# A change to a kernel

A Trainium2 kernel in raw Bass. Each change is traced through the code before it is run; then its result is given, and at the end why.

## The inputs

From the reference program:

~~~python
D_MODEL = 2048
BATCH = 1
SEQ = 512
DEPTH = 1
GRID_W = 64
ROPE_THETA = 10000.0
Q_BLOCK = 128
RMS_EPS = 1e-6
MLA_HEADS = 8
MLA_Q_RANK = 512
MLA_KV_RANK = 256
MLA_NOPE_DIM = 128
MLA_ROPE_DIM = 64
MLA_V_DIM = 128
GQA_HEADS = 8
GQA_KV_HEADS = 2
GQA_HEAD_DIM = 128
GQA_GROUP = GQA_HEADS // GQA_KV_HEADS
N_EXPERTS = 16
EC_CAPACITY = 2
EXPERT_FF = 1024
IN_WIDTHS = (
    MLA_Q_RANK,
    MLA_KV_RANK,
    MLA_ROPE_DIM,
    GQA_HEADS * GQA_HEAD_DIM,
    GQA_KV_HEADS * GQA_HEAD_DIM,
    GQA_KV_HEADS * GQA_HEAD_DIM,
    D_MODEL,
    D_MODEL,
)
IN_COLS = sum(IN_WIDTHS)
IN_SPLITS = tuple(int(s) for s in np.cumsum(IN_WIDTHS)[:-1])
kernel_name = "hybrid_mla_gqa_axial_ec_moe_encoder"
_drawn_inputs = setup_inputs
def setup_inputs(seed: int = 0) -> dict:
    key = jax.random.key(seed)
    ks = jax.random.split(key, 24)
    f32 = jnp.float32
    L = DEPTH
    def w(k, shape, fan_in):
        return jax.random.normal(k, shape, f32) * (fan_in ** -0.5)
    def gain(k, shape):
        return 1.0 + 0.02 * jax.random.normal(k, shape, f32)
    return {
        "x": jax.random.normal(ks[0], (BATCH, SEQ, D_MODEL), f32),
        "c": jax.random.normal(ks[1], (BATCH, D_MODEL), f32),
        "w_ada": w(ks[2], (L, D_MODEL, 6 * D_MODEL), D_MODEL),
        "b_ada": 0.02 * jax.random.normal(ks[3], (L, 6 * D_MODEL), f32),
        "g_mix": gain(ks[4], (L, D_MODEL)),
        "w_in": w(ks[5], (L, D_MODEL, IN_COLS), D_MODEL),
        "g_cq": gain(ks[6], (L, MLA_Q_RANK)),
        "g_ckv": gain(ks[7], (L, MLA_KV_RANK)),
        "w_uq": w(ks[8], (L, MLA_Q_RANK, MLA_HEADS * (MLA_NOPE_DIM + MLA_ROPE_DIM)), MLA_Q_RANK),
        "w_ukv": w(ks[9], (L, MLA_KV_RANK, MLA_HEADS * (MLA_NOPE_DIM + MLA_V_DIM)), MLA_KV_RANK),
        "g_qn": gain(ks[10], (L, GQA_HEAD_DIM)),
        "g_kn": gain(ks[11], (L, GQA_HEAD_DIM)),
        "w_br_a": w(ks[12], (L, MLA_HEADS * MLA_V_DIM, D_MODEL), MLA_HEADS * MLA_V_DIM),
        "w_br_b": w(ks[13], (L, GQA_HEADS * GQA_HEAD_DIM, D_MODEL), GQA_HEADS * GQA_HEAD_DIM),
        "w_out": w(ks[14], (L, D_MODEL, D_MODEL), D_MODEL),
        "g_ffn": gain(ks[15], (L, D_MODEL)),
        "w_router": w(ks[16], (L, D_MODEL, N_EXPERTS), D_MODEL),
        "w_e_gate": w(ks[17], (L, N_EXPERTS, D_MODEL, EXPERT_FF), D_MODEL),
        "w_e_up": w(ks[18], (L, N_EXPERTS, D_MODEL, EXPERT_FF), D_MODEL),
        "w_e_down": w(ks[19], (L, N_EXPERTS, EXPERT_FF, D_MODEL), EXPERT_FF),
        "g_final": gain(ks[20], (D_MODEL,)),
    }
def setup_inputs(seed=0):
    import zlib
    import numpy as np
    out = dict(_drawn_inputs(seed))
    spreads = {}
    factors = {'g_mix': 6.085,
     'g_cq': 8.0,
     'g_ckv': 8.0,
     'g_qn': 8.0,
     'g_kn': 7.905,
     'g_ffn': 2.917,
     'g_final': 2.875}
    for name, (base, spread) in spreads.items():
        noise = np.random.default_rng([zlib.crc32(name.encode()), seed]).standard_normal(out[name].shape)
        drawn = base * np.exp(spread * noise) if base else spread * noise
        out[name] = __import__('jax').numpy.asarray(drawn.astype(out[name].dtype))
    for name, factor in factors.items():
        out[name] = (out[name] * factor).astype(out[name].dtype)
    return out
~~~

## The kernel

This version passes the check below. Parts that the changes do not touch are left out, as marked.

~~~python
import math
from contextlib import ExitStack
import numpy as np
import concourse.bass as bass
from concourse import mybir
P = 128
D = 2048
S = 512
T = S // P
KD = D // P
QR, KVR, ROPE, DH = 512, 256, 64, 128
HM, HG, KVG = 8, 8, 2
LAT = QR + KVR + ROPE
GQ = (HG + 2 * KVG) * DH
NE, FF = 16, 1024
CAP = 2 * S // NE
W = 512
# ... lines 18 to 34 left out
G_Z, G_GATE = 0, 20
G_BR = G_GATE + 32
G_OUT = G_BR + 32
G_EXP = G_OUT + 16
# ... lines 39 to 48 stand in the diff
C_KC, C_KS, C_GC, C_GS, C_TRI, C_END = 768, 896, 1024, 1280, 1536, 1664
def shape_constants():
    half = ROPE // 2
    freqs = (np.float32(10000.0) ** (-np.arange(half, dtype=np.float32) / np.float32(half))).astype(np.float32)
# ... lines 53 to 58 left out
    cc, sc = tables(t % 64)
# ... lines 60 to 72 left out
def encoder_block(nc, x, c, w_ada, b_ada, g_mix, w_in, g_cq, g_ckv, w_uq, w_ukv, g_qn, g_kn,
                  w_br_a, w_br_b, w_out, g_ffn, w_router, w_e_gate, w_e_up, w_e_down, g_final,
# ... lines 75 to 77 left out
    ds = bass.ds
# ... lines 79 to 84 left out
    w_bra_v = w_br_a[0].rearrange("(k p) n -> p k n", p=P)
    w_brb_v = w_br_b[0].rearrange("(k p) n -> p k n", p=P)
    w_out_v = w_out[0].rearrange("(k p) n -> p k n", p=P)
    w_router_v = w_router[0].rearrange("(k p j) n -> p k j n", p=P, j=ROWS)
# ... lines 89 to 95 stand in the diff
        KB = 1024
        sizes = {"ring": 48 * KB, "ada": 20 * KB, "A": 79 * KB, "B": 37 * KB, "C": 32 * KB, "small": 6 * KB + 512}
        arena_at = (nc.sbuf_base + 31) // 32 * 32
        ctx.enter_context(nc.sbuf_tensor("arena", [P, sum(sizes.values()) // 4], F32))
# ... lines 100 to 104 left out
        base["AB"], sizes["AB"] = base["A"], sizes["A"] + sizes["B"]
        def at(region, offset, name, shape, dt=F32):
            size = 4 * math.prod(shape[1:])
            assert offset + size <= sizes[region], (name, offset, size)
            return nc.alloc_sbuf_tensor_at(name, shape, dt, offset=base[region] + offset)
        stage = at("ring", 0, "stage", [P, NSTAGE, 2, W])
        w_hi = at("ring", 32 * KB, "w_hi", [P, NSPLIT, 2, W], F32R)
        w_lo = at("ring", 40 * KB, "w_lo", [P, NSPLIT, 2, W], F32R)
        ada_tile = at("ada", 0, "ada_tile", [P, NADA, ADA_W])
        ada_acc = at("ada", 16 * KB, "ada_acc", [P, ADA_W])
        sil32 = at("ada", 16 * KB, "sil32", [P, KD, 32])
        zeros = at("ada", 18 * KB, "zeros", [P, W])
# ... lines 117 to 120 left out
        wq = at("ada", 0, "wq", [P, 2, 4, 256])
        wkv = at("ada", 8 * KB, "wkv", [P, 2, 2, 256])
        qn_hi, qn_lo = at("ada", 12 * KB, "qn_hi", [P, S], F32R), at("ada", 14 * KB, "qn_lo", [P, S], F32R)
        qr_hi, qr_lo = at("ada", 16 * KB, "qr_hi", [P, S], F32R), at("ada", 18 * KB, "qr_lo", [P, S], F32R)
        gt_row = at("ada", 0, "gt_row", [P, D])
        sel = at("ada", 8 * KB, "sel", [P, T, 2, CAP])
        selT = at("ada", 10 * KB, "selT", [P, S], F32R)
        h2T = at("ada", 12 * KB, "h2T", [P, 2, S])
        w_rt = at("ada", 16 * KB, "w_rt", [P, KD, NE])
        tri = at("ada", 10 * KB, "tri", [P, P])
        over = at("ada", 10 * KB + 512, "over", [P, T, 2, NE])
        limits = at("ada", 11 * KB, "limits", [NE, 2, P])
        w_rta = at("ada", 18 * KB, "w_rta", [P, KD, NE])
        shiftT = at("ada", 17 * KB, "shiftT", [NE, P])
        shift_row = at("ada", 17 * KB + 512, "shift_row", [P, NE])
# ... lines 136 to 142 left out
        xgT = at("A", 0, "xgT", [P, KD, 2, CAP])
        heT = at("A", 8 * KB, "heT", [P, 8, P])
# ... lines 145 to 152 left out
        top_rev = at("A", 3 * KB + 256, "top_rev", [32, CAP])
        top_all = at("A", 3 * KB + 512, "top_all", [32, CAP])
        top_le = at("A", 3 * KB + 768, "top_le", [32, CAP])
# ... lines 156 to 165 stand in the diff
        def expert_slot(p, c):
            if not (isinstance(p, int) and p == 0):
                return (c + 8) % NSLOT
            return NSLOT + ONCE.index(c) if c in ONCE else in_ring(c) % NSLOT
        def expert_full(p, c):
            if not (isinstance(p, int) and p == 0):
                return e_full[expert_slot(p, c)], 16 * USES * p + 16 * ((c + 8) // NSLOT)
# ... lines 173 to 178 stand in the diff
        mT = at("B", 0, "mT", [P, KD, S])
        x1 = at("B", 5 * KB, "x1", [P, T, D])
        probs_g = at("B", 0, "probs_g", [P, T, S])
# ... lines 182 to 215 left out
        xn = at("C", 0, "xn", [P, T, D])
# ... lines 217 to 223 left out
        ident = small("ident", [P, P])
# ... lines 225 to 241 left out
        aff = small("aff", [P, T, 2 * NE])
        zcol = small("zcol", [P, T * NE])
        slots = small("slots", [P, T, NE + 2])
# ... lines 245 to 250 left out
        bank = [ctx.enter_context(nc.psum_tensor(f"bank{i}", [P, W], F32)) for i in range(8)]
# ... lines 252 to 282 left out
        diag_ready, row_done, row_ready = sem("diag_ready"), sem("row_done"), sem("row_ready")
# ... lines 284 to 290 left out
        e_full = [sem(f"e_full{i}") for i in range(NSLOT)]
        once_full = [sem(f"once_full{i}") for i in range(len(ONCE))]
        e_used = sem("e_used")
        sel_ready, selT_done, selT_ready, val_done, val_ready = sem("sel_ready"), sem("selT_done"), sem("selT_ready"), sem("val_done"), sem("val_ready")
        gather_done, xg_ready, sgm_ready, silu_ready, he_ready = (
            sem("gather_done"), sem("xg_ready"), sem("sgm_ready"), sem("silu_ready"), sem("he_ready"))
        tr_done, heT_ready = sem("tr_done"), sem("heT_ready")
        y32_ready, yhi_ready, ylo_ready = sem("y32_ready"), sem("yhi_ready"), sem("ylo_ready")
# ... lines 299 to 332 left out
        def _(sp):
            def load_chunk(n, c, src):
                sp.wait_ge(lo_ready, n + 1)
                width = src.shape[2]
                sp.dma_start(stage[:, c % NSTAGE, :, 0:width], src).then_inc(stage_full[c % NSTAGE], 16)
            def load_ada(m, k, r):
                sp.wait_ge(ada_done, m + 1)
                sp.dma_start(ada_tile[:, k % NADA, :], w_ada_v[:, k, ds(r * ADA_W, ADA_W)]).then_inc(ada_full[k % NADA], 16)
            for row, n, src in ((32, 16, c[0]), (0, 16, g_mix[0]), (16, 16, g_ffn[0]), (48, 4, g_cq[0]), (52, 2, g_ckv[0])):
                sp.dma_start(prow[row:row + n, :], src.rearrange("(k p) -> k p", p=P)).then_inc(rows_in, 16)
            sp.dma_start(brow[:, :], b_ada[0].rearrange("(k p) -> k p", p=P)).then_inc(rows_in, 16)
            sp.dma_start(ffn_rows[0:KG, :, :], g_ffn[0].rearrange("(k p j) -> k p j", p=P, j=ROWS)).then_inc(rows_in, 16)
            sp.dma_start(ffn_rows[KG:3 * KG, :, :], b_ada[0, 3 * D:5 * D].rearrange("(k p j) -> k p j", p=P, j=ROWS)).then_inc(rows_in, 16)
            sp.dma_start(ident[:, :], consts[:, C_ID:C_FOLD]).then_inc(rows_in, 16)
# ... lines 347 to 349 left out
            def load_scale(n):
                for _ in range(n):
# ... lines 352 to 356 left out
                    tile, full, _ = scale_slot(m)
                    sp.dma_start(tile.rearrange("p (k n) -> p k n", k=2), w_ada_v[:, k:k + 2, col:col + W]).then_inc(full, 16)
            def load_shift(n):
                for _ in range(n):
# ... lines 361 to 371 left out
                    i, full, _ = shift_slot(m)
                    sp.dma_start(sh_tiles[i], w_ada_v[:, m % KD, ADA_W * (m // KD):ADA_W * (m // KD + 1)]).then_inc(full, 16)
# ... lines 374 to 382 left out
            for dst, a, b in ((iota, C_IOTA, C_QTAB), (qtab, C_QTAB, C_KC)):
                sp.dma_start(dst[:, :], consts[:, a:b]).then_inc(consts_in, 16)
# ... lines 385 to 429 left out
            def load_tables():
                sp.wait_ge(cor_added, 8)
                for dst, a, b in ((rope_kc, C_KC, C_KS), (rope_ks, C_KS, C_GC)):
                    sp.dma_start(dst[:, :, :], consts[:, a:b].rearrange("p (t f) -> p t f", t=T)).then_inc(tab_in, 16)
                for dst, a, b in ((rope_gc, C_GC, C_GS), (rope_gs, C_GS, C_GS + 256)):
                    sp.dma_start(dst[:, :, :, :], consts[:, a:b].rearrange("p (t h f) -> p t h f", t=T, h=2)).then_inc(tab_in, 16)
                for dst, g in zip(g_qk, (g_qn, g_kn)):
                    sp.dma_start(dst[:, :, :, :].rearrange("p r x d -> p (r x d)"), g[0].partition_broadcast(P)).then_inc(tab_in, 16)
# ... lines 438 to 455 left out
            def head_weights(b, H):
                sp.dma_start(wq[:, b, :, 0:192], w_uq_v[:, :, ds(H * 192, 192)]).then_inc(hw_full[b], 16)
                sp.dma_start(wq[:, b, :, 192:224], w_uq_v[:, :, ds(H * 192 + 160, 32)]).then_inc(hw_full[b], 16)
                sp.dma_start(wq[:, b, :, 224:256], w_uq_v[:, :, ds(H * 192 + 128, 32)]).then_inc(hw_full[b], 16)
                sp.dma_start(wkv[:, b, :, :], w_ukv_v[:, :, ds(H * 256, 256)]).then_inc(hw_full[b], 16)
# ... lines 461 to 465 left out
            def load_gates(ab, j):
                sp.dma_start(sg_in[:, ab, :, :], sig_v[:, ds(KD * ab + 4 * j, 4), :]).then_inc(sg_full[ab], 16)
# ... lines 468 to 472 left out
            with sp.Fori(1, 4) as j:
                for c4 in range(4):
                    load_chunk(N_BR + 8 * j + c4, c4, w_bra_v[:, 2 * c4:2 * c4 + 2, ds(W * j, W)])
                sp.wait_ge(acc_free, G_BR + 8 * j)
                load_gates(0, j)
                for c4 in range(4):
                    load_chunk(N_BR + 8 * j + 4 + c4, 4 + c4, w_brb_v[:, 2 * c4:2 * c4 + 2, ds(W * j, W)])
# ... lines 480 to 483 left out
            sp.dma_start(w_rt[:, :, :].rearrange("p (k j) n -> p k j n", j=ROWS), w_router_v).then_inc(wr_in, 16)
            sp.dma_start(tri[:, :], consts[:, C_TRI:C_END]).then_inc(wr_in, 16)
            for t in range(T):
                sp.wait_ge(m_lo, min(KD, 4 * t + 7))
                sp.dma_start(x1[:, t, :], x_v[:, t, :]).then_inc(x1_in, 16)
# ... lines 489 to 508 stand in the diff
                elif cc == 4:
# ... lines 510 to 536 stand in the diff
                    sp.wait_ge(res_ready, 2 * t + half + 1)
                    sp.dma_start(out_v[:, t, half * 2 * W:(half + 1) * 2 * W], res[t][:, half * 2 * W:(half + 1) * 2 * W])\
                        .then_inc(stored, 16)
            sp.wait_ge(stored, 16 * 2 * T)
        @block.tensor
        def _(pe):
            mm = nc.tensor.matmul
            pe.sem_inc(chunk_used, NSPLIT)
            pe.wait_ge(rows_in, 16 * 9)
            nc.tensor.transpose(bank[5][:, 0:54], prow[:, :], ident[0:54, 0:54])
            nc.tensor.transpose(bank[5][:, 64:160], brow[:, :], ident[0:96, 0:96])
            for j in range(ROWS):
                last = nc.tensor.transpose(bank[5][:, 160 + 3 * KG * j:160 + 3 * KG * (j + 1)], ffn_rows[:, :, j], ident[0:3 * KG, 0:3 * KG])
            last.then_inc(cols_done, 1)
            def ada_columns(i, done, count, ada_acc=ada_acc, by_rows=False):
                ada_rows = ada_acc[:, :].rearrange("q (k p j) -> q k p j", p=P, j=ROWS)
                pe.wait_ge(done, count)
                pe.wait_ge(ada_col_ready, i + 1)
                for i in range(8):
                    piece = ada_rows[:, i // ROWS, :, i % ROWS] if by_rows else ada_acc[:, i * P:(i + 1) * P]
                    last = mm(bank[7][:, i:i + 1], piece, ones[:, 0:1], start=True, stop=True)
# ... lines 558 to 562 left out
            def dense_block(n0, g0, chunks, k0, act_hi, act_lo, weights_stationary, ready=None, ready_from=0, before=None, free_from=None):
                for cc in range(chunks):
# ... lines 565 to 570 left out
                    for b in range(4):
# ... lines 572 to 574 left out
                        for i, (a, w) in enumerate(passes):
                            if b == 0 and i == 2:
                                pe.wait_ge(lo_ready, n0 + cc + 1 + NSTAGE)
                            for kk in range(2):
                                first = cc == 0 and i == 0 and kk == 0
                                end = cc == chunks - 1 and i == 2 and kk == 1
# ... lines 581 to 589 left out
            def scale_unit(q, u):
# ... lines 591 to 593 left out
                for j in range(4):
                    tile, full, count = scale_slot(m + j // 2)
                    if j % 2 == 0:
                        pe.wait_ge(full, count)
# ... lines 598 to 604 left out
            def latent_chunk(n, between):
# ... lines 606 to 609 left out
                for b in range(4):
# ... lines 611 to 618 left out
                    for i, (a, w) in enumerate([(hT_hi, w_hi), (hT_lo, w_hi), (hT_hi, w_lo)]):
                        if b == 0 and i == 2:
                            pe.wait_ge(lo_ready, N_Z + n + 1 + NSTAGE)
                        for kk in range(2):
                            first = cc == 0 and i == 0 and kk == 0 and not (second and b != 2)
                            end = cc == 7 and i == 2 and kk == 1 and not (second and b < 2)
# ... lines 625 to 674 left out
            def correction_rows(cc):
                if cc == 0:
                    pe.wait_ge(cor_rows_ready, 2)
                    for half, b in ((0, 6), (1, 4)):
                        mm(bank[b][:, 0:HALF], ones[:, :], cor_rows[:, half, :], start=True, stop=True).then_inc(cor_done, 1)
# ... lines 680 to 737 left out
            def values_two(i):
                pe.wait_ge(hw_lo, weights_split(i) + 3)
                for t in range(T):
                    if t == 2:
                        pe.wait_ge(proj_lo, 4 * i + 2)
                    rows = slice(t * P, (t + 1) * P)
                    acc = bank[6 - t // 2][:, t % 2 * 256:t % 2 * 256 + 256]
# ... lines 745 to 781 left out
            def times_v(a, kt):
# ... lines 783 to 789 left out
                mm(bank[4][:, :], v, pT[:, kt % 2, :], start=kt == 0, stop=kt == 3).then_inc(pv_done, 1)
# ... lines 791 to 822 left out
            def gate_row(q, diag):
                pe.wait_ge(diag_ready, q + 1)
                mm(bank[5][:, :], ones[:, :], diag[:, :, :], start=True, stop=True).then_inc(row_done, 1)
# ... lines 826 to 881 left out
            pe.wait_ge(row_ready, 4)
# ... lines 883 to 888 left out
            mm(bank[7][:, 64:64 + NE], shiftT[:, :], ident[0:NE, 0:NE], start=True, stop=True).then_inc(shift_done, 1)
# ... lines 890 to 896 left out
            def keep_warm(n):
                for _ in range(n):
                    mm(bank[6][:, :], ones[:, :], x1[:, 0, 0:W], start=True, stop=True)
            pe.wait_ge(aff_ready, 1)
            for i in range(2):
                last = nc.tensor.transpose(bank[4][0:64, i * P:(i + 1) * P], aff[:, 2 * i:2 * i + 2, :], ident[:, :])
            last.then_inc(affT_done, 1)
            pe.wait_ge(acc_free, G_EXP + 4)
            for q in range(4):
                pe.wait_ge(diag_ready, 5 + q)
                mm(bank[q][:, :], ones[:, :], diag1[q][:, :, :], start=True, stop=True).then_inc(row_done, 1)
            pe.wait_ge(choice_ready, 1)
            keep_warm(2)
            for i in range(2):
                pe.wait_ge(choice_ready, i + 2)
                nc.tensor.transpose(bank[5 + 2 * i][:, 0:NE], limits[:, i, :], ident[0:NE, 0:NE]).then_inc(choice_done, 1)
            pe.wait_ge(choice_ready, 5)
            mm(bank[4][:, 0:P], tri[:, :], over[:, :, :, :], start=True, stop=False)
            for n in range(1, T):
                last = mm(bank[4][:, 2 * NE * n:P], ones[:, :], over[:, 0:T - n, :, :], start=False, stop=n == T - 1)
            last.then_inc(choice_done, 1)
            keep_warm(2)
            def gather(b, u):
                for i in range(4):
                    for t in range(T):
                        last = mm(bank[b][:, i * P:(i + 1) * P], xn[:, t, (4 * u + i) * P:(4 * u + i + 1) * P],
                                  sel[:, t, :, :], start=t == 0, stop=t == T - 1)
                last.then_inc(gather_done, 1)
# ... lines 925 to 933 stand in the diff
                pe.wait_ge(ylo_ready, 4 * p + jd + 1)
                for t in range(T):
                    if jd > 0:
                        pe.wait_ge(scat_added, 16 * p + 4 * (jd - 1) + t + 1)
# ... lines 938 to 1011 stand in the diff
                    pe.wait_ge(sel_ready, p + 2)
# ... lines 1013 to 1019 stand in the diff
                    last.then_inc(tr_done, 1)
                if not last_pair:
# ... lines 1022 to 1039 stand in the diff
            pe.wait_ge(xn2_ready, T)
            for g in range(2):
                gather_two(g)
            pe_pair(0, True, False)
            with pe.Fori(1, PAIRS - 1) as p:
                pe_pair(p, False, False)
            pe_pair(PAIRS - 1, False, True)
            pe.wait_ge(y32_ready, 4 * PAIRS)
            for t in range(T):
                pe.wait_ge(scat_added, 16 * (PAIRS - 1) + 8 + t + 1)
                mm(bank[4 + t][:, :], selT[:, t * P:(t + 1) * P].bitcast(F32), y32[3][:, :], start=True, stop=True).then_inc(scat_done, 1)
        @block.scalar
        def _(act):
# ... lines 1053 to 1115 left out
            def latent_squares(col, size, stat, first):
                for t in range(T):
                    act.wait_ge(act_seq, first + t)
# ... lines 1119 to 1148 left out
            def item_hi(i):
                dst, _, gain = transposition(i)
                act.wait_ge(pro_done, i + 1)
                src = bank[5 if i > QUERY[0] else 4 + i % 2][:, :]
                if gain is None:
                    A(dst, src, ACT.Copy).then_inc(pro_hi, 1)
                else:
                    A(dst, src, ACT.Copy, scale=gain).then_inc(pro_hi, 1)
# ... lines 1157 to 1170 left out
            def gate_block(j, first, last_block=False):
# ... lines 1172 to 1188 left out
                for b in range(4):
# ... lines 1190 to 1195 left out
                    act.dma_start(sig_v[:, ds(4 * j + b, 1), :], sig[:, b:b + 1, :]).then_inc(sig_out[b], 16)
# ... lines 1197 to 1285 left out
            def square_out(j, t):
# ... lines 1287 to 1289 left out
                A(junk3[:, :], x1[:, t, ds(W * j, W)], ACT.Square, accum_out=ssq2[:, t, ds(j, 1)]).then_inc(sq2_seq, 1)
# ... lines 1291 to 1308 left out
            def normalised(t):
                A(xn[:, t, :].rearrange("q (k j p) -> q k j p", j=ROWS, p=P), x1[:, t, :].rearrange("q (k p j) -> q k j p", p=P, j=ROWS),
# ... lines 1311 to 1313 left out
            A(aff[:, :, 0:NE], slots[:, :, 0:NE], ACT.Exp).then_inc(lexp_ready, 1)
# ... lines 1315 to 1317 left out
            act.wait_ge(x1_ready, 16)
            for q in range(4):
                act.wait_ge(row_done, 5 + q)
# ... lines 1321 to 1333 stand in the diff
                             scale=a1[:, k:k + 1], bias=modcol[:, 48 + k:49 + k])
                last.then_inc(xg_ready, 1)
            def y_round(p, jd):
                act.wait_ge(y32_ready, 4 * p + jd + 1)
# ... lines 1338 to 1340 left out
            def final_square(jd, t):
                act.wait_ge(scat_added, 16 * (PAIRS - 1) + 4 * jd + t + 1)
# ... lines 1343 to 1346 left out
                    final_square(jd, t)
            def final_std(t):
                act.wait_ge(std3_ready, t + 1)
# ... lines 1350 to 1361 stand in the diff
                A(selT[:, :], bank[4][:, :], ACT.Copy).then_inc(selT_ready, 1)
                if not last_pair:
                    tokens(p + 1, 0, 4)
                for j in range(2):
                    act.wait_ge(tr_done, 2 * p + j + 1)
                    A(heT[:, 4 * j:4 * j + 4, :], bank[6 + j][:, :].rearrange("p (f c) -> p f c", f=4), ACT.Copy)\
                        .then_inc(heT_ready, 1)
                if not last_pair:
                    for u in range(1, 4):
                        tokens(p + 1, u, 4 + u % 2)
                if last_pair:
# ... lines 1373 to 1375 left out
            with act.Fori(1, PAIRS - 1) as p:
                act_pair(p, False, False)
            act_pair(PAIRS - 1, False, True)
            final_squares(0)
            y_round(PAIRS - 1, 2)
# ... lines 1381 to 1389 left out
        def _(dve):
# ... lines 1391 to 1417 left out
            V.tensor_copy(pcol[:, 16:32].rearrange("p (k j) -> p k j", j=ROWS), ffn_cols[:, 0, :, :]).then_inc(cols_ready, 1)
            V.tensor_copy(bcol[:, 48:80].rearrange("p (s k j) -> p s k j", s=2, j=ROWS), ffn_cols[:, 1:3, :, :]).then_inc(cols_ready, 1)
# ... lines 1420 to 1423 left out
            V.tensor_copy(sil32[:, :, 0:1], siluc[:, :].unsqueeze(2)).then_inc(siluc_ready, 1)
# ... lines 1425 to 1436 left out
            def shift_steps(n):
                for _ in range(n):
# ... lines 1439 to 1441 left out
                    i, full, count = shift_slot(m)
                    dve.wait_ge(full, count)
# ... lines 1444 to 1460 left out
            def ada_finish(i, r):
                dve.wait_ge(ada_col_done, i + 2)
                V.tensor_tensor(modcol[:, ds(8 * r, 8)], bank[7][:, 0:8], bcol[:, ds(8 * r, 8)], ALU.add).then_inc(ada_col_ready, 1)
# ... lines 1464 to 1525 left out
            V.tensor_copy(sh32[:, :, 0:1], modcol[:, 0:KD].unsqueeze(2)).then_inc(sh32_ready, 1)
# ... lines 1527 to 1587 left out
            def item_lo(i):
                _, dst, gain = transposition(i)
                hi_part = transposition(i)[0].bitcast(F32)
                src = bank[5 if i > QUERY[0] else 4 + i % 2][:, :]
                dve.wait_ge(pro_hi, i + 1)
                if gain is None:
                    V.tensor_tensor(dst, src, hi_part, ALU.subtract).then_inc(pro_ready, 1)
                else:
                    V.scalar_tensor_tensor(dst, src, gain, hi_part, ALU.mult, ALU.subtract).then_inc(pro_ready, 1)
# ... lines 1597 to 1704 left out
            def gate_diag(col, dst):
                V.tensor_tensor(dst[:, :, :], ident[:, :].unsqueeze(1).broadcast_to([P, 4, P]),
                                modcol[:, ds(col, 4)].unsqueeze(2).broadcast_to([P, 4, P]), ALU.mult).then_inc(diag_ready, 1)
            def gate_row(q, j):
                dve.wait_ge(row_done, q + 1)
                V.tensor_copy(gt_row[:, ds(j * W, W)], bank[5][:, :]).then_inc(row_ready, 1)
# ... lines 1711 to 1713 left out
            def branch_block(j, last_block, first_lo=1):
                gate_diag(32 + 4 * j, diag0)
                for half in range(2):
# ... lines 1717 to 1726 left out
                    for b in range(4):
# ... lines 1728 to 1733 left out
                        else:
                            V.tensor_tensor(m_tmp[:, :].unsqueeze(1), prod, gate, ALU.mult).then_inc(acc_free, 1)
                            dve.wait_ge(acc_free, g0 + b + 5)
                            V.tensor_tensor(m_b, m_b, m_tmp[:, :].unsqueeze(1), ALU.add).then_inc(mT_ready, 1)
# ... lines 1738 to 1752 left out
            def add_out(j, n_next):
                for b in range(4):
                    wait_bank(dve, G_OUT // 4 + j, b, N_OUT + 8 * j + 8)
                    V.tensor_tensor(m_tmp[:, :], bank[b][:, :], gt_row[:, ds(W * j, W)], ALU.mult).then_inc(acc_free, 1)
                    dve.wait_ge(acc_free, G_OUT + 4 * j + b + 5)
                    V.tensor_tensor(x1[:, b, ds(W * j, W)], x1[:, b, ds(W * j, W)], m_tmp[:, :], ALU.add).then_inc(x1_ready, 1)
# ... lines 1759 to 1776 left out
            V.tensor_tensor(w_rta[:, :, :], w_rt[:, :, :], a1[:, :].unsqueeze(2).broadcast_to([P, KD, NE]), ALU.mult).then_inc(wrta_ready, 1)
# ... lines 1778 to 1809 left out
            src = affT[:, :]
            for i in range(CAP // 8):
                link(V.max(top[:, 8 * i:8 * i + 8], src))
                if i < CAP // 8 - 1:
                    link(V.match_replace(work[:, i % 2, :], top[:, 8 * i:8 * i + 8], src, -1.0))
                    src = work[:, i % 2, :]
# ... lines 1816 to 1845 left out
            def y_scaled(p, jd, chunks):
                dve.wait_ge(e_used, EC * p + chunks)
                V.scalar_tensor_tensor(y32[jd][:, :], bank[jd][:, :], val[:, 0:1], gt_row[:, jd * W:(jd + 1) * W],
                                       ALU.mult, ALU.mult).then_inc(y32_ready, 1)
# ... lines 1850 to 1860 left out
            def y_added(p):
                for jd in range(4):
                    y_scaled(p, jd, EC)
# ... lines 1864 to 1871 left out
            def dve_pair(p, first, last_pair):
                if not first:
# ... lines 1874 to 1877 left out
                dve.wait_ge(val_done, p + 1)
                V.tensor_copy(val[0:64, :], bank[5][0:64, 0:1])
                V.tensor_copy(val[64:128, :], bank[5][64:128, 1:2]).then_inc(val_ready, 1)
# ... lines 1881 to 1897 stand in the diff
                    y_scaled(p, 3, EC)
            select(0)
            dve_pair(0, True, False)
            with dve.Fori(1, PAIRS - 1) as p:
                dve_pair(p, False, False)
            dve_pair(PAIRS - 1, False, True)
# ... lines 1904 to 1906 left out
            def results(t):
                dve.wait_ge(rstd3_ready, t + 1)
                link(V.reciprocal(rstd[:, t:t + 1], ssq[:, 12 + t:13 + t]))
                for half in range(2):
                    cols = slice(half * 2 * W, (half + 1) * 2 * W)
                    V.scalar_tensor_tensor(res[t][:, cols], x1[:, t, cols], rstd[:, t:t + 1], gf_row[:, cols], ALU.mult, ALU.mult)\
                        .then_inc(res_ready, 1)
            add_scattered_tile(PAIRS - 1, 3, 0)
            add_scattered_tile(PAIRS - 1, 3, 1)
            square_sum(0)
            add_scattered_tile(PAIRS - 1, 3, 2)
            square_sum(1)
            add_scattered_tile(PAIRS - 1, 3, 3)
# ... lines 1920 to 1954 left out
~~~

## The check

Each version is built for the chip and then run in the instruction-level simulator with its race detector on. The run must end, and the outputs must be finite and agree with the reference within bounds. A version can fail by a data race, a semaphore race, a deadlock, NaN or inf, wrong values, a read of memory that it has not written, or a refusal by the build. The simulator fills memory that was never written with NaN and refuses most reads of bytes that still belong to an earlier tile.

## Change 1, to the kernel above

~~~diff
--- before.py
+++ after.py
@@ -39,10 +39,11 @@
 PAIRS = NE // 2
 KEYS0, KEYS1 = 7, 12
 QUERY = [8, 9, 10, 11, 13, 14, 15, 16]
-ROWS = 2
+ROWS = 4
 KG = KD // ROWS
 DJ = ROWS // 2
-EC, NSLOT = 6 * KG, 24 // ROWS
+STEPS = KD // 2
+EC, NSLOT = 6 * STEPS, 12
 USES = EC // NSLOT
 ONCE = (15, 45, 46, 47)
 C_ID, C_FOLD, C_IOTA, C_QTAB = 0, 128, 192, 256
@@ -89,7 +90,7 @@
     w_gate_v = w_e_gate[0].rearrange("e (k p j) n -> k p e (j n)", p=P, j=ROWS)
     w_up_v = w_e_up[0].rearrange("e (k p j) n -> k p e (j n)", p=P, j=ROWS)
     w_down_v = w_e_down[0].rearrange("e (k p j) n -> k p e (j n)", p=P, j=DJ)
-    w_down_last_v = w_e_down[0].rearrange("e (k p j) n -> k e p j n", p=P, j=2 * ROWS)
+    w_down_last_v = w_e_down[0].rearrange("e (k p j) n -> k e p j n", p=P, j=4)
     sig_v = sig_gates.rearrange("(m p) s -> p m s", p=P)
     ctx = ExitStack()
     with ctx:
@@ -156,10 +157,12 @@
         keep = at("A", 4 * KB, "keep", [P, T, NE])
         place = at("A", 4 * KB + 256, "place", [P, T, NE])
         room = at("A", 4 * KB + 512, "room", [P, NE])
-        e_slot = [at("ring", 8 * i * KB, f"e_slot{i}", [P, ROWS, 2 * W]) for i in range(6)]
-        e_slot += [at("AB", (44 + 8 * i) * KB, f"e_slot{6 + i}", [P, ROWS, 2 * W]) for i in range(5)]
-        e_slot += [at("ada", 12 * KB, "e_slot11", [P, ROWS, 2 * W])]
-        e_slot += [at("A", o * KB, f"e_first{i}", [P, ROWS, 2 * W]) for i, o in enumerate((12, 20, 28, 36))]
+        e_slot = [at("ring", 8 * i * KB, f"e_slot{i}", [P, 2, 2 * W]) for i in range(6)]
+        e_slot += [at("AB", (44 + 8 * i) * KB, f"e_slot{6 + i}", [P, 2, 2 * W]) for i in range(5)]
+        e_slot += [at("ada", 12 * KB, "e_slot11", [P, 2, 2 * W])]
+        e_slot += [at("A", o * KB, f"e_first{i}", [P, 2, 2 * W]) for i, o in enumerate((12, 20, 28, 36))]
+        e_wide = [at("ring", 16 * i * KB, f"e_wide{i}", [P, 4 * 2 * W]) for i in range(3)]
+        e_wide += [at("AB", (44 + 16 * i) * KB, f"e_wide{3 + i}", [P, 4 * 2 * W]) for i in range(2)]
         res = [at("A", 8 * i * KB, f"res{i}", [P, D]) for i in (0, 1, 6, 7)]
         def in_ring(c):
             return c - sum(o < c for o in ONCE)
@@ -173,6 +176,15 @@
             if c in ONCE:
                 return once_full[ONCE.index(c)], 16
             return e_full[expert_slot(p, c)], 16 * (in_ring(c) // NSLOT) + 16
+        def wide_slot(m):
+            return (m + 4) % 6
+        def wide_full(p, m):
+            n = wide_slot(m)
+            count = 16 * USES * p + 16 * ((m + 4) // 6)
+            return [(e_full[2 * n + i], count) for i in range(2 if n == 5 else 1)]
+        def last_full(c):
+            s = (c + 8) % NSLOT
+            return e_full[s - s % 2], 16 * (USES * (PAIRS - 1) + (c + 8) // NSLOT) + 16 * ((c - 32) // NSLOT + 1)
         x_sb = at("B", 0, "x_sb", [P, T, D])
         zc = at("B", 0, "zc", [P, T, LAT])
         zg = at("B", 13 * KB, "zg", [P, T, GQ])
@@ -489,20 +501,33 @@
             with sp.Fori(1, 4) as j:
                 for c8 in range(8):
                     load_chunk(N_OUT + 8 * j + c8, c8, w_out_v[:, 2 * c8:2 * c8 + 2, ds(W * j, W)])
-            def load_expert_chunk(p, c, last_pair):
-                stage_of, g, e = c // (2 * KG), c % (2 * KG) // 2, c % 2
-                slot = e_slot[expert_slot(p, c)]
-                if stage_of == 2 and last_pair and g < KG // 2:
-                    rows = slice(g % 2 * ROWS, (g % 2 + 1) * ROWS)
-                    dst, src = slot[:, :, :], w_down_last_v[g // 2, 2 * p + e, :, rows, 0:2 * W]
-                elif stage_of == 2 and last_pair:
-                    jd, u = 2 + (g - KG // 2) // 2, g % 2
+            def load_first_chunk(c):
+                stage_of, step, e = c // (2 * STEPS), c % (2 * STEPS) // 2, c % 2
+                src = (w_gate_v, w_up_v, w_down_v)[stage_of][step // 2][:, e:e + 1, step % 2 * 4 * W:(step % 2 + 1) * 4 * W]
+                slot = e_slot[expert_slot(0, c)]
+                sp.dma_start(slot[:, :, :].rearrange("p j n -> p (j n)").unsqueeze(1), src).then_inc(expert_full(0, c)[0], 16)
+            def load_wide_chunk(p, m):
+                stage_of, g, e = m // (2 * KG), m % (2 * KG) // 2, m % 2
+                src = (w_gate_v, w_up_v, w_down_v)[stage_of][g][:, ds(2 * p + e, 1), :]
+                n = wide_slot(m)
+                if n < 5:
+                    sp.dma_start(e_wide[n][:, :].unsqueeze(1), src).then_inc(e_full[2 * n], 16)
+                else:
+                    for i in range(2):
+                        slot = e_slot[2 * n + i][:, :, :].rearrange("p j n -> p (j n)").unsqueeze(1)
+                        sp.dma_start(slot, src[:, :, i * 4 * W:(i + 1) * 4 * W]).then_inc(e_full[2 * n + i], 16)
+            def load_last_chunk(c):
+                step, e = (c - 4 * STEPS) // 2, c % 2
+                slot = e_slot[expert_slot(PAIRS - 1, c)]
+                expert = 2 * (PAIRS - 1) + e
+                if step < STEPS // 2:
+                    rows = slice(step % 2 * 2, step % 2 * 2 + 2)
+                    dst, src = slot[:, :, :], w_down_last_v[step // 2, expert, :, rows, 0:2 * W]
+                else:
+                    jd, u = 2 + (step - STEPS // 2) // 2, step % 2
                     dst = slot[:, :, :].rearrange("p j (i n) -> p (j i) n", n=W)
-                    src = w_down_last_v[u, 2 * p + e, :, :, jd * W:(jd + 1) * W]
-                else:
-                    src = (w_gate_v, w_up_v, w_down_v)[stage_of][g][:, ds(2 * p + e, 1), :]
-                    dst = slot[:, :, :].rearrange("p j n -> p (j n)").unsqueeze(1)
-                sp.dma_start(dst, src).then_inc(expert_full(p, c)[0], 16)
+                    src = w_down_last_v[u, expert, :, :, jd * W:(jd + 1) * W]
+                sp.dma_start(dst, src).then_inc(last_full(c)[0], 16)
             for cc in range(NSLOT):
                 if cc < 4:
                     sp.wait_ge(lo_ready, N_EXP + 2 * cc + 2)
@@ -510,27 +535,30 @@
                     sp.wait_ge(chunk_used, N_EXP + NSPLIT)
                 elif cc == 11:
                     sp.wait_ge(lsub_ready, 1)
-                load_expert_chunk(0, cc, False)
+                load_first_chunk(cc)
             for cc in ONCE[2:]:
-                load_expert_chunk(0, cc, False)
+                load_first_chunk(cc)
             sp.wait_ge(row_done, 8)
             for cc in ONCE[:2]:
-                load_expert_chunk(0, cc, False)
+                load_first_chunk(cc)
             ring = [c for c in range(EC) if c not in ONCE]
             for n in range(NSLOT, len(ring)):
                 sp.wait_ge(e_used, ring[n - NSLOT] + 1)
-                load_expert_chunk(0, ring[n], False)
-            for cc in range(EC):
-                sp.wait_ge(e_used, ring[len(ring) + cc - NSLOT] + 1 if cc < NSLOT else EC + cc - NSLOT + 1)
-                load_expert_chunk(1, cc, False)
+                load_first_chunk(ring[n])
+            for m in range(EC // 2):
+                sp.wait_ge(e_used, ring[len(ring) + 2 * m + 1 - NSLOT] + 1 if m < NSLOT // 2 else EC + 2 * m + 2 - NSLOT)
+                load_wide_chunk(1, m)
             with sp.Fori(2, PAIRS - 1) as p:
-                for cc in range(EC):
-                    sp.wait_ge(e_used, EC * p + cc - NSLOT + 1)
-                    load_expert_chunk(p, cc, False)
-            for cc in range(EC):
+                for m in range(EC // 2):
+                    sp.wait_ge(e_used, EC * p + 2 * m + 2 - NSLOT)
+                    load_wide_chunk(p, m)
+            for m in range(2 * STEPS):
+                sp.wait_ge(e_used, EC * (PAIRS - 1) + 2 * m + 2 - NSLOT)
+                load_wide_chunk(PAIRS - 1, m)
+            for cc in range(4 * STEPS, EC):
                 sp.wait_ge(e_used, EC * (PAIRS - 1) + cc - NSLOT + 1)
-                load_expert_chunk(PAIRS - 1, cc, True)
-            sp.wait_ge(xg_ready, KG + 4 * (PAIRS - 1))
+                load_last_chunk(cc)
+            sp.wait_ge(xg_ready, STEPS + 4 * (PAIRS - 1))
             sp.dma_start(gf_row[:, :], g_final.partition_broadcast(P)).then_inc(wr_in, 16)
             for t in range(T):
                 for half in range(2):
@@ -925,9 +953,9 @@
             def gather_two(g):
                 if g >= 4:
                     pe.wait_ge(xg_ready, g - 3)
-                for i in range(ROWS):
+                for i in range(2):
                     for t in range(T):
-                        last = mm(bank[4 + g % 4][:, i * P:(i + 1) * P], xn[:, t, (ROWS * g + i) * P:(ROWS * g + i + 1) * P],
+                        last = mm(bank[4 + g % 4][:, i * P:(i + 1) * P], xn[:, t, (2 * g + i) * P:(2 * g + i + 1) * P],
                                   sel[:, t, :, :], start=t == 0, stop=t == T - 1)
                 last.then_inc(gather_done, 1)
             def scatter(p, jd):
@@ -938,74 +966,97 @@
                     mm(bank[4 + t][:, :], selT[:, t * P:(t + 1) * P], y_hi[jd % 2][:, :], start=True, stop=False)
                     mm(bank[4 + t][:, :], selT[:, t * P:(t + 1) * P], y_lo[jd][:, :], start=False, stop=True)\
                         .then_inc(scat_done, 1)
-            def chunks_full(p, c):
+            def product(acc, stationary, weights, first, end):
+                for h in range(len(acc)):
+                    for e in range(2):
+                        last = mm(acc[h][64 * e:64 * e + 64, :], stationary(e), weights(h, e), start=first, stop=end)
+                return last
+            def first_full(c):
                 for e in range(2):
-                    pe.wait_ge(*expert_full(p, c + e))
-            def up_chunks(p, c, b0, g):
-                chunks_full(p, c)
+                    pe.wait_ge(*expert_full(0, c + e))
+                return [e_slot[expert_slot(0, c + e)] for e in range(2)]
+            def up_first(c, b0, step):
+                slots = first_full(c)
+                for j in range(2):
+                    k = 2 * step + j
+                    last = product(bank[b0:b0 + 2], lambda e: xgT[:, k, e, :],
+                                   lambda h, e: slots[e][:, j, h * W:(h + 1) * W], k == 0, k == KD - 1)
+                last.then_inc(e_used, 2)
+            def down_first(c, k):
+                slots = first_full(c)
+                last = product(bank[0:4], lambda e: heT[:, k, 64 * e:64 * e + 64],
+                               lambda h, e: slots[e][:, h // 2, h % 2 * W:(h % 2 + 1) * W], k == 0, k == 7)
+                last.then_inc(e_used, 2)
+            def wide_chunks(p, m):
+                for e in range(2):
+                    for full, count in wide_full(p, m + e):
+                        pe.wait_ge(full, count)
+            def up_wide(p, m, b0, g):
+                wide_chunks(p, m)
                 for j in range(ROWS):
                     k = ROWS * g + j
-                    for h in range(2):
-                        for e in range(2):
-                            last = mm(bank[b0 + h][64 * e:64 * e + 64, :], xgT[:, k, e, :],
-                                      e_slot[expert_slot(p, c + e)][:, j, h * W:(h + 1) * W], start=k == 0, stop=k == KD - 1)
-                last.then_inc(e_used, 2)
-            def down_chunks(p, c, g):
-                chunks_full(p, c)
+                    last = product(bank[b0:b0 + 2], lambda e: xgT[:, k, e, :],
+                                   lambda h, e: e_slot[2 * wide_slot(m + e) + j // 2][:, j % 2, h * W:(h + 1) * W], k == 0, k == KD - 1)
+                last.then_inc(e_used, 4)
+            def down_wide(p, m, g):
+                wide_chunks(p, m)
                 for j in range(DJ):
                     k = DJ * g + j
-                    for h in range(4):
-                        for e in range(2):
-                            last = mm(bank[h][64 * e:64 * e + 64, :], heT[:, k, 64 * e:64 * e + 64],
-                                      e_slot[expert_slot(p, c + e)][:, 2 * j + h // 2, h % 2 * W:(h % 2 + 1) * W], start=k == 0, stop=k == 7)
+                    last = product(bank[0:4], lambda e: heT[:, k, 64 * e:64 * e + 64],
+                                   lambda h, e: e_slot[2 * wide_slot(m + e) + j][:, h // 2, h % 2 * W:(h % 2 + 1) * W], k == 0, k == 7)
+                last.then_inc(e_used, 4)
+            def last_chunks(c):
+                pe.wait_ge(*last_full(c))
+                return [e_slot[expert_slot(PAIRS - 1, c + e)] for e in range(2)]
+            def down_half_chunks(c, u):
+                slots = last_chunks(c)
+                for j in range(2):
+                    k = 2 * u + j
+                    last = product(bank[0:2], lambda e: heT[:, k, 64 * e:64 * e + 64],
+                                   lambda h, e: slots[e][:, j, h * W:(h + 1) * W], k == 0, k == 7)
                 last.then_inc(e_used, 2)
-            def down_half_chunks(p, c, m):
-                chunks_full(p, c)
-                for j in range(ROWS):
-                    k = ROWS * m + j
-                    for h in range(2):
-                        for e in range(2):
-                            last = mm(bank[h][64 * e:64 * e + 64, :], heT[:, k, 64 * e:64 * e + 64],
-                                      e_slot[expert_slot(p, c + e)][:, j, h * W:(h + 1) * W], start=k == 0, stop=k == 7)
+            def down_quarter_chunks(c, jd, u):
+                slots = last_chunks(c)
+                for i in range(4):
+                    k = 4 * u + i
+                    last = product(bank[jd:jd + 1], lambda e: heT[:, k, 64 * e:64 * e + 64],
+                                   lambda h, e: slots[e][:, i // 2, i % 2 * W:(i % 2 + 1) * W], k == 0, k == 7)
                 last.then_inc(e_used, 2)
-            def down_quarter_chunks(p, c, jd, u):
-                chunks_full(p, c)
-                for i in range(2 * ROWS):
-                    k = 2 * ROWS * u + i
-                    for e in range(2):
-                        last = mm(bank[jd][64 * e:64 * e + 64, :], heT[:, k, 64 * e:64 * e + 64],
-                                  e_slot[expert_slot(p, c + e)][:, i // 2, i % 2 * W:(i % 2 + 1) * W], start=k == 0, stop=k == 7)
-                last.then_inc(e_used, 2)
+            def selection(p):
+                for t in range(T):
+                    last = nc.tensor.transpose(bank[4][:, t * P:(t + 1) * P], sel[:, t, :, :], ident[:, :])
+                last.then_inc(selT_done, 1)
+                for t in range(T):
+                    last = mm(bank[5][:, 0:2], sel[:, t, :, :], aff[:, t, ds(2 * p, 2)], start=t == 0, stop=t == T - 1)
+                last.then_inc(val_done, 1)
             def pe_pair(p, first, last_pair):
-                for g in range(KG):
-                    k_end = ROWS * (g + 1)
-                    if first:
+                if first:
+                    for step in range(STEPS):
+                        if step == 0:
+                            pe.wait_ge(row_ready, 8)
+                        pe.wait_ge(xg_ready, step + 1)
+                        up_first(2 * step, 0, step)
+                        if step + 2 < STEPS:
+                            gather_two(step + 2)
+                    for step in range(STEPS):
+                        up_first(2 * STEPS + 2 * step, 2, step)
+                        if step == 1:
+                            pe.wait_ge(xg_ready, STEPS)
+                            selection(p)
+                else:
+                    for g in range(KG):
                         if g == 0:
-                            pe.wait_ge(row_ready, 8)
-                        pe.wait_ge(xg_ready, g + 1)
-                    elif g == 0:
-                        pe.wait_ge(y32_ready, 4 * p - 2)
-                        pe.wait_ge(xg_ready, KG + 4 * p)
-                    up_chunks(p, 2 * g, 0, g)
-                    if first and g + 2 < KG:
-                        gather_two(g + 2)
-                    if not first and k_end % 4 == 0:
-                        scatter(p - 1, k_end // 4 - 1)
-                for g in range(KG):
-                    if g == 0 and not first:
-                        pe.wait_ge(y32_ready, 4 * p)
-                    up_chunks(p, 2 * KG + 2 * g, 2, g)
-                    if ROWS * (g + 1) == 4:
-                        if first:
-                            pe.wait_ge(xg_ready, KG)
-                        else:
+                            pe.wait_ge(y32_ready, 4 * p - 2)
+                            pe.wait_ge(xg_ready, STEPS + 4 * p)
+                        up_wide(p, 2 * g, 0, g)
+                        scatter(p - 1, g)
+                    for g in range(KG):
+                        if g == 0:
+                            pe.wait_ge(y32_ready, 4 * p)
+                        up_wide(p, 2 * KG + 2 * g, 2, g)
+                        if g == 0:
                             pe.wait_ge(scat_added, 16 * p)
-                        for t in range(T):
-                            last = nc.tensor.transpose(bank[4][:, t * P:(t + 1) * P], sel[:, t, :, :], ident[:, :])
-                        last.then_inc(selT_done, 1)
-                        for t in range(T):
-                            last = mm(bank[5][:, 0:2], sel[:, t, :, :], aff[:, t, ds(2 * p, 2)], start=t == 0, stop=t == T - 1)
-                        last.then_inc(val_done, 1)
+                            selection(p)
                 pe.wait_ge(selT_ready, p + 1)
                 pe.wait_ge(val_ready, p + 1)
                 if not last_pair:
@@ -1013,7 +1064,7 @@
                     gather(4, 0)
                 for h in range(2):
                     pe.wait_ge(he_ready, 2 * p + h + 1)
-                    dj = 2 * ROWS if last_pair else DJ
+                    dj = 4 if last_pair else DJ
                     he_rows = sg[:, h, :].rearrange("q (k p j) -> q k p j", p=P, j=dj)
                     for f in range(4):
                         last = nc.tensor.transpose(bank[6 + h][:, f * P:(f + 1) * P], he_rows[:, f // dj, :, f % dj], ident[:, :])
@@ -1022,18 +1073,24 @@
                     gather(5, 1)
                 pe.wait_ge(silu_ready, 2 * p + 2)
                 pe.wait_ge(heT_ready, 2 * p + 2)
-                if not last_pair:
+                def gather_beside(k_end):
+                    if k_end in (4, 6):
+                        u = k_end // 2
+                        pe.wait_ge(xg_ready, STEPS + 4 * p + u - 1)
+                        gather(2 + u, u)
+                if first:
+                    for k in range(8):
+                        down_first(4 * STEPS + 2 * k, k)
+                        gather_beside(k + 1)
+                elif not last_pair:
                     for g in range(KG):
-                        down_chunks(p, 4 * KG + 2 * g, g)
-                        if DJ * (g + 1) in (4, 6):
-                            u = DJ * (g + 1) // 2
-                            pe.wait_ge(xg_ready, KG + 4 * p + u - 1)
-                            gather(2 + u, u)
+                        down_wide(p, 4 * KG + 2 * g, g)
+                        gather_beside(DJ * (g + 1))
                 else:
-                    for m in range(KG // 2):
-                        down_half_chunks(p, 4 * KG + 2 * m, m)
+                    for u in range(STEPS // 2):
+                        down_half_chunks(4 * STEPS + 2 * u, u)
                     for i in range(4):
-                        down_quarter_chunks(p, 5 * KG + 2 * i, 2 + i // 2, i % 2)
+                        down_quarter_chunks(5 * STEPS + 2 * i, 2 + i // 2, i % 2)
                         if i < 3:
                             scatter(p, i)
             pe.wait_ge(sel_ready, 1)
@@ -1321,13 +1378,13 @@
                 A(gt_row[:, q * W:(q + 1) * W], bank[q][:, :], ACT.Copy).then_inc(row_ready, 1)
             def first_tokens(g):
                 act.wait_ge(gather_done, g + 1)
-                for i in range(ROWS):
-                    k = ROWS * g + i
+                for i in range(2):
+                    k = 2 * g + i
                     last = A(xgT[:, k, :, :], bank[4 + g % 4][:, i * P:(i + 1) * P].rearrange("p (e c) -> p e c", e=2), ACT.Identity,
                              scale=a1[:, k:k + 1], bias=modcol[:, 48 + k:49 + k])
                 last.then_inc(xg_ready, 1)
             def tokens(p, u, b):
-                act.wait_ge(gather_done, KG + 4 * (p - 1) + u + 1)
+                act.wait_ge(gather_done, STEPS + 4 * (p - 1) + u + 1)
                 for i in range(4):
                     k = 4 * u + i
                     last = A(xgT[:, k, :, :], bank[b][:, i * P:(i + 1) * P].rearrange("p (e c) -> p e c", e=2), ACT.Identity,
@@ -1350,12 +1407,12 @@
                 A(ssq[:, 12 + t:13 + t], ssq[:, 8 + t:9 + t], ACT.Sqrt, bias=eps_c[:, :], scale=1.0 / D).then_inc(rstd3_ready, 1)
             def act_pair(p, first, last_pair):
                 if first:
-                    for g in range(KG):
+                    for g in range(STEPS):
                         first_tokens(g)
                 else:
                     for jd in range(4):
                         y_round(p - 1, jd)
-                act.wait_ge(e_used, EC * p + 2 * KG)
+                act.wait_ge(e_used, EC * p + 2 * STEPS)
                 for j in range(2):
                     A(sg[:, j, :], bank[j][:, :], ACT.Sigmoid).then_inc(sgm_ready, 1)
                 act.wait_ge(selT_done, p + 1)
@@ -1881,17 +1938,17 @@
                 if not last_pair:
                     select(p + 1)
                 for j in range(2):
-                    dve.wait_ge(e_used, EC * p + 4 * KG)
+                    dve.wait_ge(e_used, EC * p + 4 * STEPS)
                     dve.wait_ge(silu_ready, 2 * p + j + 1)
                     V.tensor_tensor(sg[:, j, :], bank[2 + j][:, :], sg[:, j, :], ALU.mult).then_inc(he_ready, 1)
                 dve.wait_ge(val_ready, p + 1)
                 if last_pair:
                     for jd in range(2):
-                        y_scaled(p, jd, 5 * KG)
+                        y_scaled(p, jd, 5 * STEPS)
                     for jd in range(2):
                         y_rest(p, jd)
                     add_scattered(p, 0)
-                    y_scaled(p, 2, 5 * KG + KG // 2)
+                    y_scaled(p, 2, 5 * STEPS + STEPS // 2)
                     y_rest(p, 2)
                     add_scattered(p, 1)
                     add_scattered(p, 2)
~~~

### Trace

1. The diff, in order.
- Constants: ROWS 2→4, so KG 8→4 and DJ 1→2. STEPS=8, EC=48, NSLOT=12, USES=4 (the last three keep their values).
- `w_down_last_v`: j=4, as 2*ROWS was.
- Slots: `e_slot` stays [P,2,1024]. New `e_wide`, 5 tensors of [P,4096], in ring and AB.
- Helpers `wide_slot`, `wide_full`, `last_full` on `e_full`.
- SP: `load_first_chunk`, `load_wide_chunk`, `load_last_chunk` and their `e_used` waits.
- PE: `gather_two`, `product`, first/wide/last consumers, `selection`, `gather_beside`; banks 0-7.
- ACT and DVE: KG→STEPS in counts.

2. Space. `e_wide[0..2]` lie at ring 0, 16, 32 KiB, each 16384 B, ending at 48 KiB, the ring size. `e_wide[3]` and `[4]` lie at AB 44 and 60, ending at 76. `e_slot` 6..9 lie at 44, 52, 60, 68, so wide n covers exactly slots 2n and 2n+1 for n<5. Slots 10 (AB 76..84) and 11 (ada 12..20) are not adjacent; n=5 is filled by two DMAs. `x1` starts at AB 79+5=84. No overlap.

3. Do the first pair's DMAs carry what PE reads? Gate at c=6: step=3, view group 1, columns 2048:4096, hence j'=2,3. `up_first` has k=2*3+j=6,7, and 4*1+2=6. Down: FF is 4*128*2; step 3 gives group 1, row 1 of 2048 floats. `down_first(4*STEPS+2*k, k)` with k=3 uses `heT[:, 3]`. The transposes take `he_rows[:, f // dj, :, f % dj]` with dj=2: block 3 is group 1, j=1. They match.

4. Token side: `xn` is written through "q (k j p)" from x1's "q (k p j)" with j=ROWS, and `w_router_v`, `w_rt`, the `pcol` and `bcol` copies use ROWS too. `ada_rows` splits 1024 columns into 2 groups of 4 rows, and i//4, i%4 cover i=0..7. The ffn transposes write bank 5 columns 160+12j up to 208, with identity 12×12. That is the same end as 160+24*2.

5. Wide operands. `src` is [P,1,4096], and `e_wide[n][:, :].unsqueeze(1)` is the same shape. Row j of an up chunk is `e_slot[2n+j//2][:, j%2, ...]`: byte 4096*j, as written. Down row j is 8192 B, slot 2n+j, column h*W through h//2 and h%2. Matches. The bytes are written under the name e_wide and read under e_slot; both are fixed-address views of the same bytes, and the DMA fills all 16 KiB before the wait passes.

6. Are the full counts right at the change from pair 0? Ring chunks number 44: slots 0..7 get 4 fills (64), slots 8..11 get 3 (48). Pair 1, m=0: n=4, count 64+16*(4//6)=64, and e_full[8] reaches 48+16=64. m=1: n=5, e_full[10] and [11] both wait 64 and both are incremented. m=2: n=0, count 80=64+16. Middle, p=3 m=9: n=1, count 192+32=224; fills of slot 2 are 4 (pair 0), 4, 4, then m=3 and m=9, in all 14, 224. Good.

7. Are wide slots free when overwritten? m=0 waits ring[33]+1=35; slots 8,9 hold ring indices 32,33, chunks 33 and 34. e_used moves by 2 in pair 0, so 35 means 36, past chunk 35. m=1 waits ring[35]+1=37, chunks 35,36, met at 38. m=5 waits ring[43]+1=45, chunks 43,44, met at 46. m=6 waits 48+12+2-12=50; m=0 and 1 are released by +4 at 52, and 48 does not meet it. m=23 waits 84, and m=17 belongs to group 8, released at 48+36=84. Slots with odd numbers are covered because both halves share these waits and pair 0's consumer waited their own semaphores.

8. Could this stall? PE needs m and m+1. With six slots, three pairs fit; loads wait only on groups three earlier. `last.then_inc(e_used, 4)` over 12 groups gives 48 a pair. No cycle.

9. Last pair. SP loads m=0..15 wide, then chunks 32..47 singly on `e_full[s - s % 2]`. c=32: s=4, e_full[4] stands at 480 after m=10 (448+32), two DMAs bring 512; the formula gives 16*(28+3)+16=512. c=38: s=10, 480+32=512, 16*31+16. c=40: s=0, 496+32=528, 16*32+16. c=44: s=4 again, 512+32=544, 16*32+32. c=46: s=6, likewise 544.

10. Two DMAs share one semaphore there; can the count be met early? The Trainium skill's DMA page warns that increments of a second DMA may fill the count of the first. PE waits only for the sum of both, and `last_full(c)` is called with even c. c=44 waits e_used 336+44-12+1=369, reached only at 370, after PE passed 512. No intermediate wait exists.

11. Overwrite in that tail: c=32 waits 357; m=10 is released at 336+24=360, and the value before it is 356. c=36 waits 361, met at 364. c=40 waits 365, met at 368. c=47 waits 372, met at 372. Ordered.

12. Last-pair data. `down_half_chunks` u=3: k=6,7; DMA step 3 gives group 1, rows 2:4. Quarter c=42: step 5, jd=2, u=1, matching `2 + i // 2, i % 2` at i=1. dj=4 lays heT as 4*group+row. Correct.

13. Other waits. ACT waits EC*p+16: 4 groups*4. DVE waits +32, then 40 after four halves, 44 after two quarters. `scatter(p - 1, g)` runs g=0..3 after k=4,8,12,16, as before; `selection` after k=4. `gather_beside` fires at 4 and 6, with xg_ready 8+4p+1 and +2. The gather_two and first_tokens pairing keeps 8 rounds over banks 4..7, waiting xg_ready g-3 from g=4.

14. `product` keeps the h, e order; its lambdas run inside the call, so k and j are current. e=0 writes partitions 0..63 and e=1 64..127, different quadrants, so their start flags clear separate bits under the skill's PSUM rule. `bank[jd:jd+1]` is a list of one.

15. What stays unseen. `ffn_rows` has 3*KG rows of P*ROWS floats, growing from 1 KiB to 2 KiB a partition; its allocation line is left out. The interiors of `scale_unit` and the shift path are left out too. The printed uses follow ROWS, so no fault is shown.

16. Weighing. Counts, slots, layouts and waits all close. The riskiest new access is the last pair's two DMAs on one semaphore, closed by `pe.wait_ge(*last_full(c))` at 512, 528 and 544. The residual risk is ffn_rows' place. The forecast is that the version should pass.

Verdict before the run: it passes the check (chance of passing: 82 in 100).

### Result

The version read memory that it had not written, or went out of bounds.

~~~text
RuntimeError: Attempt to read data for sbuf tensor e_slot8_118 (id: 76) accessed memory that's potentially conflicting with
  - e_wide4_130 (line 110, 
~~~

## Trying a fix

Step 5 met this place and judged it safe: `e_slot8` (AB 60 to 68 KiB) lies in `e_wide4` (60 to 76). Pair 1's m=0 gives `wide_slot` 4, so SP fills `e_wide4` and `up_wide` reads `e_slot[8]`, bytes belonging to the other name. `down_wide` has the same slip; both reads need the written name.

~~~diff
--- before.py
+++ after.py
@@ -992,4 +992,9 @@
                     for full, count in wide_full(p, m + e):
                         pe.wait_ge(full, count)
+            def wide_block(m, i):
+                n = wide_slot(m)
+                if n < 5:
+                    return e_wide[n][:, i * W:(i + 1) * W]
+                return e_slot[2 * n + i // 4][:, i % 4 // 2, i % 2 * W:(i % 2 + 1) * W]
             def up_wide(p, m, b0, g):
                 wide_chunks(p, m)
@@ -997,5 +1002,5 @@
                     k = ROWS * g + j
                     last = product(bank[b0:b0 + 2], lambda e: xgT[:, k, e, :],
-                                   lambda h, e: e_slot[2 * wide_slot(m + e) + j // 2][:, j % 2, h * W:(h + 1) * W], k == 0, k == KD - 1)
+                                   lambda h, e: wide_block(m + e, 2 * j + h), k == 0, k == KD - 1)
                 last.then_inc(e_used, 4)
             def down_wide(p, m, g):
@@ -1004,5 +1009,5 @@
                     k = DJ * g + j
                     last = product(bank[0:4], lambda e: heT[:, k, 64 * e:64 * e + 64],
-                                   lambda h, e: e_slot[2 * wide_slot(m + e) + j][:, h // 2, h % 2 * W:(h % 2 + 1) * W], k == 0, k == 7)
+                                   lambda h, e: wide_block(m + e, 4 * j + h), k == 0, k == 7)
                 last.then_inc(e_used, 4)
             def last_chunks(c):
~~~

Block 2j+h of an up chunk and 4j+h of a down chunk name the same bytes as before, now through `e_wide` for n below 5 and through `e_slot` for n=5, as the DMAs write them. Space, waits and counts stay. The last pair writes `e_slot` over `e_wide` before it reads `e_slot`, which should hand the bytes back. A later fault in pairs 1 to 7 could still have been hidden, so some risk remains. Chance of passing: 88 in 100.

The patched version passed the check.

The run confirms that wide chunks can be read under the names their DMAs write, and that the last pair's `e_slot` fills over `e_wide` are accepted. It does not test the `up_wide` and `down_wide` hunks apart, and the patched version was not run on a chip. The patch only quiets the check: the program reads the same bytes after the same waits. It gives up no overlap and no part of the change.

## Why change 1 failed

The deciding rule comes from the stated check together with the message: for most reads, bytes must be read under the tensor that last wrote them. Before the change, both the DMA and the matmul took a slot from `e_slot`, so writer and reader had one name. The first-pair path still does.

By the code, a chip would read the same, already landed bytes, since the waits are unchanged. Only the checker objects; a chip is not run.

The trace in hindsight. Step 5 went wrong where it closed the point with "both are fixed-address views of the same bytes". It assumed that equal addresses suffice, while each `at(...)` call allocates its own tensor through `alloc_sbuf_tensor_at`.

Setting `sp.dma_start(e_wide[n][:, :].unsqueeze(1), src)` beside the `e_slot[...]` operand in `up_wide` would have shown the mismatch. Step 2 had already found that wide n covers slots 2n and 2n+1. Step 16 then ranked the shared semaphore as the riskiest new access, though the name change was. The patched version leaves that semaphore as it was, and it passed.

The counts in steps 6, 7, 9 and 11 recount correctly. For c=38, 480 holds because `e_full[8]`, `e_full[10]` and `e_full[11]` begin pair 7 at 432, not 448, and take three wide fills; `e_full[9]` is not incremented after pair 0.

To carry over. When a change gives a buffer a second, overlapping allocation, check that every read uses the tensor that last wrote those bytes. Equal addresses and complete waits do not satisfy this simulator.
